# A change to a kernel

A Trainium2 kernel in raw Bass. Each change is traced through the code before it is run; then its result is given, and at the end why.

## The inputs

From the reference program:

~~~python
D_MODEL = 1024
BATCH = 1
SEQ = 1024
DEPTH = 2
DEC_BATCH = 8
DEC_SEQ = 16
PAST_LEN = 256
CHUNK = 64
HEAD_DIM = 64
D_MIX = D_MODEL
D_CONV = D_MIX // 4
CONV_WIDTH = 3
D_ATTN = D_MIX // 2
ATTN_HEADS = D_ATTN // HEAD_DIM
KV_HEADS = 2
GQA_GROUP = ATTN_HEADS // KV_HEADS
D_KV = KV_HEADS * HEAD_DIM
WINDOW = 128
WIN_CHUNKS = WINDOW // CHUNK
ROPE_DIM = HEAD_DIM // 4
ROPE_THETA = 500000.0
D_GMLP = D_MIX // 4
GMLP_HEADS = D_GMLP // HEAD_DIM
GMLP_CHUNK = 128
D_FF = 4 * D_MODEL
D_IN_PROJ = 3 * D_CONV + D_ATTN + 2 * D_KV + 2 * D_GMLP
EPS = 1e-6
kernel_name = "hymba_style_streaming_conv_swa_gmlp"
_drawn_inputs = setup_inputs
def setup_inputs(seed: int = 0) -> dict:
    key = jax.random.key(seed)
    ks = jax.random.split(key, 20)
    f32 = jnp.float32
    def nrm(k, shape, s):
        return jax.random.normal(k, shape, f32) * s
    w_buf = min(WINDOW, PAST_LEN)
    return {
        "x_prompt": nrm(ks[0], (BATCH, SEQ, D_MODEL), 1.0),
        "x_sample": nrm(ks[1], (DEC_BATCH, DEC_SEQ, D_MODEL), 1.0),
        "cache_conv": nrm(ks[2], (DEPTH, DEC_BATCH, CONV_WIDTH - 1, D_CONV), 1.0),
        "cache_k": nrm(ks[3], (DEPTH, DEC_BATCH, w_buf, KV_HEADS, HEAD_DIM), 1.0),
        "cache_v": nrm(ks[4], (DEPTH, DEC_BATCH, w_buf, KV_HEADS, HEAD_DIM), 1.0),
        "w_norm1": 1.0 + nrm(ks[5], (DEPTH, D_MODEL), 0.02),
        "w_in": nrm(ks[6], (DEPTH, D_MODEL, D_IN_PROJ), D_MODEL ** -0.5),
        "w_conv": nrm(ks[7], (DEPTH, CONV_WIDTH, D_CONV), CONV_WIDTH ** -0.5),
        "attn_sinks": nrm(ks[8], (DEPTH, ATTN_HEADS), 1.0),
        "gmlp_ln_g": 1.0 + nrm(ks[9], (DEPTH, D_GMLP), 0.02),
        "gmlp_ln_b": nrm(ks[10], (DEPTH, D_GMLP), 0.02),
        "w_spatial": nrm(ks[11], (DEPTH, GMLP_HEADS, GMLP_CHUNK, GMLP_CHUNK), GMLP_CHUNK ** -0.5),
        "b_spatial": 1.0 + nrm(ks[12], (DEPTH, GMLP_HEADS, GMLP_CHUNK), 0.1),
        "w_group_norm": 1.0 + nrm(ks[13], (DEPTH, D_MIX), 0.02),
        "w_out": nrm(ks[14], (DEPTH, D_MIX, D_MODEL), D_MIX ** -0.5),
        "w_norm2": 1.0 + nrm(ks[15], (DEPTH, D_MODEL), 0.02),
        "w_ff1": nrm(ks[16], (DEPTH, D_MODEL, D_FF), D_MODEL ** -0.5),
        "w_ff2": nrm(ks[17], (DEPTH, D_FF, D_MODEL), D_FF ** -0.5),
        "w_norm_final": 1.0 + nrm(ks[18], (D_MODEL,), 0.02),
    }
def setup_inputs(seed=0):
    import zlib
    import numpy as np
    out = dict(_drawn_inputs(seed))
    spreads = {}
    factors = {'attn_sinks': 6.944,
     'gmlp_ln_g': 21.339,
     'gmlp_ln_b': 20.396,
     'w_group_norm': 2.885,
     'w_norm2': 2.678,
     'w_norm_final': 24.488}
    for name, (base, spread) in spreads.items():
        noise = np.random.default_rng([zlib.crc32(name.encode()), seed]).standard_normal(out[name].shape)
        drawn = base * np.exp(spread * noise) if base else spread * noise
        out[name] = __import__('jax').numpy.asarray(drawn.astype(out[name].dtype))
    for name, factor in factors.items():
        out[name] = (out[name] * factor).astype(out[name].dtype)
    return out
~~~

## The kernel

This version passes the check below. Parts that the changes do not touch are left out, as marked.

~~~python
from contextlib import ExitStack
import numpy as np
import concourse.bass as bass
from concourse import mybir
F32 = mybir.dt.float32
F32R = mybir.dt.float32r
ALU = mybir.AluOpType
ACT = mybir.ActivationFunctionType
AX_X = mybir.AxisListType.X
P = 128
D = 1024
SEQ = 1024
DEPTH = 2
DEC_BATCH = 8
# ... lines 15 to 18 left out
HEADS = 8
G4 = 4
# ... lines 21 to 25 left out
TS = T - 1
ROWS = T * P
KD = D // P
GROUPS = 3
GW = ROWS // GROUPS
FB = 16
# ... lines 32 to 35 left out
COL_CONV, COL_Q, COL_KVU, COL_VG = 0, 768, 1280, 1792
U_CONV, U_KVU, U_VG, U_Q, U_OUT, U_FF, U_END = 0, 12, 20, 32, 40, 56, 68
PAD_IDS = range(28, 32)
UNITS = U_END - len(PAD_IDS)
RAW = 4
# ... lines 41 to 46 left out
ROW_OPS = ("P5", "P7", "P6", "P3")
ROW_RAW = ("P1", "P2", "P4")
# ... lines 49 to 54 left out
HG = HR // 2
FORD = ("P1", "P2", "P5", "P6", "P7", "P4", "P3")
# ... lines 57 to 62 left out
def real(i):
    whole, i = divmod(i, U_END)
    return whole * UNITS + i - len([p for p in PAD_IDS if p < i])
class Signal:
    def __init__(self, nc, ctx, name, plan, now, by=1, primed=None):
        self.base = 0 if primed is None else 1
        self.sem = ctx.enter_context(nc.semaphore(name))
        self.plan = plan.setdefault(name, {})
        self.now, self.by, self.n, self.seen = now, by, 0, {}
        plan.setdefault("all", []).append(self)
        if primed is not None:
            primed.append(self.sem)
    def tick(self, key=None):
        if self.now["l"] == 0:
            self.n += self.by
            self.seen[key] = self.n
        return self.sem, self.by
    def at(self, key):
        n = self.plan.get(key, self.by)
        return self.sem, self.now["l"] * self.plan.get("total", self.by) + n + self.base
    def before(self, key):
        assert self.base
        return self.sem, self.now["l"] * self.plan.get(key, self.by) + self.base
class Primed:
    def __init__(self, nc, ctx, name, primed):
        self.sem = ctx.enter_context(nc.semaphore(name))
        primed.append(self.sem)
    def count(self, n):
        return self.sem, n + 1
def program(nc, io, plan):
# ... lines 93 to 96 left out
    with ExitStack() as ctx:
        cursor = [16512]
        def place(name, shape, dt=F32, at=None):
            size = int(np.prod(shape[1:])) * 4
            if at is None:
                at = cursor[0]
                cursor[0] += (size + 15) // 16 * 16
            return nc.alloc_sbuf_tensor_at(name, shape, dt, offset=at, align_bytes=16)
# ... lines 105 to 107 left out
        hTh, hTl = h_all[:, 0], h_all[:, 1]
# ... lines 109 to 111 left out
        u_sb = place("u_sb", [P, T, 256], at=base_u)
        kT = place("kT", [P, ROWS], at=base_u + 9216)
        v_sb = place("v_sb", [P, T, P], at=base_u + 13824)
        yc = place("yc", [P, 2, ROWS], at=base_u + 18432)
        base_c = base_u + 27648
        aT = place("aT", [P, ROWS], at=base_c)
# ... lines 118 to 124 stand in the diff
        wl = place("w_lo", [P, 8, 512], F32R)
        raw = place("w_raw", [P, RAW, 512])
        base_n = cursor[0]
        xn = place("xn", [P, 2, D])
        gN = place("gN", [P, D])
        S = place("S", [P, 2, HEADS * P], at=base_n)
        pT = place("pT", [P, HEADS * P], at=base_n + 8192)
        wnat = place("wnat", [P, 4, P], at=base_n)
        kc = place("kc", [P, 4, P], at=base_n + 2048)
# ... lines 134 to 140 stand in the diff
        base_r = cursor[0]
        cursor[0] += 6144
        base_h = base_u - 2 * KD * ROWS * 4
        ring_all = place("ring_all", [P, 2, KD, ROWS], F32R, at=base_h)
        b_all = place("b_all", [P, 2, KD, ROWS], at=base_h)
        z_all = place("z_all", [P, 2, KD, ROWS], F32R, at=base_h)
        s1 = place("s1", [P, 2, 4, HR], F32R, at=base_n)
# ... lines 148 to 167 left out
        part = [place(f"part{p}", [P, 512], at=base_u + 2048 * p) for p in range(HALF)]
# ... lines 169 to 175 left out
        ident = place("ident", [P, P])
        cosb = place("cosb", [P, T, ROPE])
        sinb = place("sinb", [P, T, ROPE])
        base_l = cursor[0]
# ... lines 180 to 189 stand in the diff
        ccT = place("ccT", [P, 2, 16])
        ones = place("ones", [P, HEADS])
        nhalf = place("nhalf", [P, 4])
        rtA = place("rtA", [P, HEADS, ROPE])
# ... lines 194 to 209 left out
        ps = ctx.enter_context(nc.psum_tensor("ps", [P, 8, 512], F32))
        ff_ops = nc.dram_tensor("ff_ops", [DEPTH, len(ROW_OPS), FB, P, 2, 512], F32).ap()
        ff_raw = nc.dram_tensor("ff_raw", [DEPTH, len(ROW_RAW), FB, P, 512], F32).ap()
        x_kept = nc.dram_tensor("x_kept", [DEPTH, T, P, D], F32).ap()
        ff_last = nc.dram_tensor("ff_last", [DEPTH, FB, P, 2, 2, P], F32).ap()
        now = {"l": 0}
        primed = []
        def sig(name, by=1, primed=None):
            return Signal(nc, ctx, name, plan, now, by, primed)
        def plain(name):
            return ctx.enter_context(nc.semaphore(name))
# ... lines 221 to 226 left out
        w_hi_done = plain("w_hi_done")
        w_ready = Primed(nc, ctx, "w_ready", primed)
# ... lines 229 to 251 left out
        layer_in = sig("layer_in", 16)
        g1_in = sig("g1_in", 16)
        g2_in = sig("g2_in", 16)
        mid_in = sig("mid_in", 16)
        diag_in = sig("diag_in", 16)
        vs_in = sig("vs_in", 16)
        conv_sent = sig("conv_sent", 16)
        outs = sig("outs", 16)
        norm_ss, norm_ms, norm_r, xn_ready = sig("norm_ss"), sig("norm_ms"), sig("norm_r"), sig("xn_ready", primed=primed)
        norm_T, norm_hi, norm_lo = sig("norm_T", primed=primed), sig("norm_hi"), sig("norm_lo")
        conv_full, a_done, z_done, yc_done = sig("conv_full"), sig("a_done"), sig("z_done"), sig("yc_done")
        cc_T, cc_done, zst_T, zst_out = sig("cc_T"), sig("cc_done"), sig("zst_T"), sig("zst_out")
        kvu_full, kn_raw, kvu_done = sig("kvu_full"), sig("kn_raw"), sig("kvu_done")
        k_rot, kT_full, kT_done = sig("k_rot"), sig("kT_full"), sig("kT_done")
# ... lines 266 to 279 stand in the diff
        next_ss, next_ms, next_r = plain("next_ss"), plain("next_ms"), plain("next_r")
        fin_in, fin_y = plain("fin_in"), plain("fin_y")
        fin_out = plain("fin_out")
        block = ctx.enter_context(nc.Block())
        def tile(t):
            return slice(t * P, (t + 1) * P)
# ... lines 286 to 342 left out
        def raw_landed(n):
            first = real(U_OUT + 8)
            halves = len([u for u in range(first, min(n + 1, first + 8)) if u % RAW == n % RAW])
            return 16 * (now["l"] * (UNITS // RAW + 8 // RAW) + n // RAW + 1 + halves)
        def released(i):
            return w_used.count(now["l"] * UNITS + real(i + 1))
        def first_splits(t):
            return {2: (0,), 3: (1,), 5: (2,), 7: (3,)}.get(t, ())
# ... lines 351 to 356 stand in the diff
            for t in tiles:
                src = x_prompt[0, tile(t), :] if t < TS else x_sample.rearrange("b s d -> (b s) d")
                engine.dma_start(x[:, t, :], src).then_inc(x_in[t], 16)
        @block.sync
        def _(sp):
            load_x(sp, (0,))
            sp.dma_start(gN[:], w_norm1[0:1, :].broadcast_to([P, D])).then_inc(*g1_in.tick(None))
# ... lines 364 to 368 left out
            def load(dst, src, signal, key=None):
                sp.dma_start(dst, src, allow_slow_non_contiguous=True).then_inc(*signal.tick(key))
            def unit(n, shift, dst, src):
                l, s = now["l"], n % RAW
                if isinstance(shift, int) and n < RAW:
                    sp.wait_ge(*w_ready.count(l * (UNITS + n - RAW + 1)))
                else:
                    sp.wait_ge(*w_ready.count(l * UNITS + shift + (n - RAW + 1)))
                sp.dma_start(dst, src).then_inc(raw_in[s], 16)
# ... lines 378 to 416 left out
            def load_ring(n):
# ... lines 418 to 420 left out
                if kind_of(n) in ROW_RAW:
                    src = ff_raw[now["l"], ROW_RAW.index(kind_of(n)), grp * HALF:(grp + 1) * HALF]
                    sp.dma_start(ring[n % 4][:, :, 1, :].bitcast(F32), src.rearrange("j p n -> p j n")).then_inc(
                        ring_in[n % 4], 16)
                    return
                src = ff_ops[now["l"], ROW_OPS.index(kind_of(n)), grp * HALF:(grp + 1) * HALF]
                for h in range(2):
                    sp.dma_start(ring[n % 4][:, :, h, :].bitcast(F32),
                                 src[:, :, h, :].rearrange("j p n -> p j n")).then_inc(ring_in[n % 4], 16)
            def f_units(b):
                if b == CB:
                    sp.wait_ge(*w_ready.count((now["l"] + 1) * UNITS))
                else:
                    sp.wait_ge(f_lo, fop(b - 1, len(FORD) - 1))
                for j in range(4):
                    c, hk = divmod(j, 2)
                    k0, c0 = now["l"] * KD + 4 * hk, (2 * b + c) * P
                    sp.dma_start(raw[:, j, :].rearrange("p (k e) -> p k e", k=4),
                                 ff1_k[bass.ds(k0, 4), :, bass.ds(c0, P)].rearrange("k p e -> p k e")).then_inc(
# ... lines 440 to 447 left out
            def load_last(grp):
                src = ff_last[now["l"], grp * HALF:(grp + 1) * HALF]
                sp.dma_start(ring_all[:, 0, 4:8, HR:HR + 512].bitcast(F32),
                             src.rearrange("j p h c n -> p j (h c n)")).then_inc(last_landed, 16)
            for l in range(DEPTH):
                now["l"] = l
                for cb in range(6):
                    if cb == 4:
# ... lines 456 to 462 stand in the diff
                                 cache_k[l, b, CHUNK:2 * CHUNK].rearrange("r h d -> r (h d)"), mid_in, "last")
                    col = COL_CONV + (cb % 3) * 256 + (cb // 3) * P
                    for hk in range(2):
                        cols_unit(2 * cb + hk, 0, in_k, l * KD + 4 * hk, col)
                def in_units(first, col, cols):
                    for k in range(KD):
                        rows_unit(real(first + k), 0, in_rows, l * D + k * P, col, cols)
# ... lines 470 to 478 left out
                sp.wait_ge(*mixed_full.at(TS))
# ... lines 480 to 484 left out
                for part in range(2):
                    for n in range(2):
                        for j in range(4):
                            i = real(U_OUT + 8 * part + 4 * n + j)
                            cols = slice(n * 512, n * 512 + 512)
                            s = i % RAW
                            if part == 1:
                                r0 = l * D + 256 + HD * j
                                unit(i, 0, raw[0:HD, s, :], out_rows[bass.ds(r0, HD), cols])
                                sp.dma_start(raw[HD:P, s, :], out_rows[bass.ds(r0 + HD * G4, HD), cols]).then_inc(
# ... lines 495 to 514 left out
                last = FB - 1
                sp.wait_ge(f_lo, fop(last, 6))
# ... lines 517 to 520 left out
                sp.wait_ge(f_used, fop(last, 2))
# ... lines 522 to 525 left out
                sp.wait_ge(f_used, fop(last, 5))
                load_last(0)
                load_w2(b21, "b21", 0, 1, 0)
                sp.wait_ge(f_used, fop(last, 6))
# ... lines 530 to 567 left out
        def _(pool):
            for sem in primed:
                pool.nop(nofuse=True).then_inc(sem, 1)
            nc.gpsimd.memset(ident[:], 0.0).then_inc(ident_set, 1)
            nc.gpsimd.memset(ones[:], 1.0).then_inc(const_set, 1)
# ... lines 573 to 578 left out
            def load(dst, src, signal, key=None):
                pool.dma_start(dst, src, allow_slow_non_contiguous=True).then_inc(*signal.tick(key))
            def powers():
                for t in range(T):
                    pool.wait_ge(*norm_ss.at(t))
                    here()
                    nc.gpsimd.tensor_scalar(ms[:, t:t + 1], ss[:, t:t + 1], 1.0 / D, EPS, ALU.mult,
                                            ALU.add).then_inc(*norm_ms.tick(t))
# ... lines 587 to 589 left out
            def next_powers(layers):
                for k, t in enumerate(final_order(layers)):
                    pool.wait_ge(next_ss, layers * T + k + 1)
                    here()
                    nc.gpsimd.tensor_scalar(ms[:, t:t + 1], ss[:, t:t + 1], 1.0 / D, EPS, ALU.mult,
                                            ALU.add).then_inc(next_ms, 1)
# ... lines 596 to 600 left out
            for l in range(DEPTH):
                now["l"] = l
                pool.wait_ge(*mix_lo.before(TS))
                here()
                if l > 0:
                    pool.wait_ge(last_sent, 16 * l * FB)
                for c in range(2):
# ... lines 608 to 613 stand in the diff
                         layer_in)
                load(lng[:], ln_g[bass.ds(l, 1), :].broadcast_to([P, 256]), layer_in)
                load(lnb[:], ln_b[bass.ds(l, 1), :].broadcast_to([P, 256]), layer_in)
                load(bsp[:, 0, :], b_spatial[l].rearrange("g p -> p g"), layer_in)
                load(sink[:, 0, :], sinks[bass.ds(l, 1), :].broadcast_to([P, HEADS]), layer_in)
                for b in range(DEC_BATCH):
                    load(bsp[16 * b:16 * b + 16, 1, :],
                         b_spatial[l, :, 0:16].rearrange("g p -> p g"), layer_in)
# ... lines 622 to 634 left out
                for t in range(T):
                    pool.wait_ge(*mv_done.at(t))
                    here()
                    nc.gpsimd.tensor_scalar(ve[:, t % 2:t % 2 + 1], mv[:, t % 2, 1:2], 1.0, EPS, ALU.mult,
                                            ALU.add).then_inc(*ve_done.tick(t))
# ... lines 640 to 642 left out
                pool.wait_ge(*vn_ready.at(TS))
# ... lines 644 to 649 left out
                pool.wait_ge(*pv_full.at(TS))
# ... lines 651 to 653 left out
                if l == DEPTH - 1:
                    pool.wait_ge(pair_done, pair_count(STAGES - 4, HALF - 1))
                    pool.dma_start(gN[:], w_final.rearrange("(a d) -> a d", a=1).broadcast_to([P, D])).then_inc(fin_in, 16)
                next_powers(l + 1)
            pool.wait_ge(*conv_sent.at("last"))
            pool.wait_ge(*outs.at("last"))
        @block.scalar
        def _(act):
            def split(ids, cols=512):
                for i in ids:
                    l, n = now["l"], real(i)
                    act.wait_ge(raw_in[n % RAW], raw_landed(n))
# ... lines 666 to 673 stand in the diff
                    act.wait_ge(*norm_T.at((2, t - 2)))
                else:
                    act.wait_ge(*pT_full.at(TS))
                nc.scalar.activation(xn[:, t % 2, :], x[:, t, :], ACT.Square,
# ... lines 678 to 693 left out
            def norm_high(w, t):
                for h, bank in enumerate(norm_banks(w, t)):
                    act.wait_ge(*norm_T.at((w, t)))
                    nc.scalar.activation(hTh[:, 4 * h:4 * h + 4, tile(t)],
                                         ps[:, bank, :].rearrange("p (k n) -> p k n", k=4),
                                         ACT.Copy).then_inc(*norm_hi.tick((w, t, h)))
            def relu_part(c, g):
# ... lines 701 to 708 left out
                nc.scalar.activation(q[:, s, g * GW:(g + 1) * GW], ps[:, 3 * (c % 2) + g, 0:GW],
                                     ACT.Relu).then_inc(relu_done.sem, 1)
            def square_part(c, g):
                act.wait_ge(*relu_done.count(now["l"] * 2 * CB * GROUPS + h_count(c, g)))
# ... lines 713 to 732 left out
            def rows_high(b, ks):
                l = now["l"]
                parts = row_parts(b)
                for k in ks:
# ... lines 737 to 740 left out
                    nc.scalar.activation(row_op[:, o % 3, 0, :], parts[name], ACT.Copy).then_inc(row_hi, 1)
            def last_high(b):
# ... lines 743 to 745 left out
                nc.scalar.activation(last_op[:, 0], q[:, first:first + 2, SEQ:], ACT.Copy).then_inc(last_hi, 1)
# ... lines 747 to 798 left out
            def ring_high(n):
                if kind_of(n) in ROW_RAW:
                    act.wait_ge(*ring_landed(n))
                    for j in range(HALF):
                        nc.scalar.activation(ring[n % 4][:, j, 0, :], ring[n % 4][:, j, 1, :].bitcast(F32),
                                             ACT.Copy).then_inc(ring_hi, 1)
            def copy_part(n, p):
# ... lines 806 to 813 left out
                nc.scalar.activation(part[p][:], ps[:, pair_bank(n, p), :], ACT.Copy).then_inc(part_set, 1)
            act.wait_ge(const_set, 1)
            nc.scalar.activation(es[:], ones[:], ACT.Square).then_inc(tables_in, 1)
# ... lines 817 to 820 left out
            for l in range(DEPTH):
# ... lines 822 to 833 left out
                nc.scalar.activation(ccT[:], ps[:, 7, 0:32].rearrange("p (c n) -> p c n", c=2),
                                     ACT.Copy).then_inc(*cc_done.tick())
                def conv_a(c):
                    for g in range(GROUPS):
# ... lines 838 to 840 left out
                        nc.scalar.activation(aT[:, g * GW:(g + 1) * GW], ps[:, (4, 0)[(3 * c) % 2] + g, 0:GW],
                                             ACT.Copy).then_inc(*a_done.tick((c, g)))
                def conv_state(c):
                    act.wait_ge(*zst_T.at(c))
                    nc.scalar.activation(cp_out[:, c * P:(c + 1) * P], ps[0:2, 7, 0:P], ACT.Copy).then_inc(
                        *zst_out.tick((c, 0)))
                    nc.scalar.activation(cs_out[:, :, c * P:(c + 1) * P],
                                         ps[0:DEC_BATCH, 7, P:3 * P].rearrange("b (j n) -> b j n", j=2), ACT.Copy).then_inc(
# ... lines 849 to 855 left out
                for t in range(T + 1):
                    if t < T:
# ... lines 858 to 865 left out
                        nc.scalar.activation(kn[:, t % 2, :], bank[:, 0:P], ACT.Copy).then_inc(*kn_raw.tick(t))
                        nc.scalar.activation(v_sb[:, t, :], bank[:, P:2 * P], ACT.Copy).then_inc(
                            *kvu_done.tick((t, "v")))
                        nc.scalar.activation(u_sb[:, t, :], bank[:, 2 * P:512], ACT.Gelu).then_inc(*kvu_done.tick(t))
                    if t == 1:
                        conv_state(1)
                    if t >= 1:
                        act.wait_ge(*kT_full.at(t - 1))
                        nc.scalar.activation(kT[:, tile(t - 1)], ps[:, 6 + (t - 1) % 2, 0:P],
                                             ACT.Copy).then_inc(*kT_done.tick(t - 1))
                    if t == TS:
                        split(range(U_VG + 4, U_VG + 8), 256)
                def gate_rows(t):
                    act.wait_ge(*(vg_full.at(t) if t < TS else released(U_VG + 7)))
                    if t >= 2:
# ... lines 881 to 891 stand in the diff
                    if t >= 1:
                        act.wait_ge(*qT_full.at(t - 1))
                    nc.scalar.activation(qn[:].rearrange("p (h g d) -> p g h d", h=G4, g=2),
                                         ps[:, 0, :].rearrange("p (g h d) -> p g h d", g=2, h=G4),
                                         ACT.Copy).then_inc(*qn_raw.tick(t))
                for i in range(TS):
                    gate_rows(i)
                    if i == 0:
                        act.wait_ge(*prep_T.at("ws"))
                        bank = ps[:, 4, :].rearrange("p (g n) -> p g n", g=4)
                        nc.scalar.activation(wsT[0:64], bank[0:64], ACT.Copy).then_inc(*ws_done.tick("a"))
                        nc.scalar.activation(wsT[64:128, :, 64:128], bank[64:128, :, 64:128],
                                             ACT.Copy).then_inc(*ws_done.tick("act"))
                        act.wait_ge(*prep_T.at("kc"))
                        nc.scalar.activation(kcT[:], ps[:, 5, :], ACT.Copy).then_inc(*kc_done.tick())
# ... lines 907 to 922 left out
                def copy_qT(t):
# ... lines 924 to 926 left out
                    src = ps[:, 2, :]
                    if t < TS:
                        nc.scalar.activation(qT[:], src, ACT.Copy).then_inc(*qT_done.tick(t))
                    else:
                        sv = src.rearrange("p (h b q) -> p b h q", h=G4, b=DEC_BATCH)
                        dv = qT[:].rearrange("p (b h q) -> p b h q", b=DEC_BATCH, h=G4)
                        nc.scalar.activation(dv, sv, ACT.Copy).then_inc(*qT_done.tick(t))
                for i in range(T + 4):
# ... lines 935 to 940 left out
                    if 1 <= i <= T:
# ... lines 942 to 944 left out
                        nc.scalar.activation(S[:, t % 2, 0:w], S[:, t % 2, 0:w], ACT.Exp, scale=SC).then_inc(
                            *exp_done.tick((t, 0)))
                        nc.scalar.activation(es[:], sd[:], ACT.Exp, scale=SC).then_inc(*exp_done.tick(t))
                    if i == TS:
                        copy_qT(TS)
                    if i == T + 1:
                        split(range(U_OUT + 4, U_OUT + 8))
# ... lines 952 to 970 stand in the diff
                        if t >= 1:
                            act.wait_ge(*pv_full.at(t - 1))
                        else:
                            act.wait_ge(*outs.at("last"))
                        n = P if t < TS else KEYS_S
                        nc.scalar.activation(pT[0:n, 0:512], ps[0:n, 5, :], ACT.Copy)
                        nc.scalar.activation(pT[0:n, 512:1024], ps[0:n, 6, :], ACT.Copy).then_inc(*pT_done.tick(t))
                split(range(U_OUT + 8, U_OUT + 16))
# ... lines 979 to 1073 left out
        def _(dve):
            steps = [0]
            def link(ins):
                steps[0] += 1
# ... lines 1078 to 1090 stand in the diff
                    dve.wait_ge(*(norm_T.at((1, t - 2)) if t >= 2 else norm_T.before((2, TS))))
                else:
                    dve.wait_ge(*norm_r.at(t))
                dve.wait_ge(*(g1_in if w == 1 else g2_in).at(None))
                V.scalar_tensor_tensor(xn[:, t % 2, :], x[:, t, :], rs[:, t:t + 1], gN[:], ALU.mult,
                                       ALU.mult).then_inc(*xn_ready.tick((w, t)))
            def norm_low(w, t):
                for h, bank in enumerate(norm_banks(w, t)):
                    dve.wait_ge(*norm_hi.at((w, t, h)))
                    V.tensor_tensor(hTl[:, 4 * h:4 * h + 4, tile(t)],
                                    ps[:, bank, :].rearrange("p (k n) -> p k n", k=4),
                                    hTh[:, 4 * h:4 * h + 4, tile(t)].bitcast(F32),
                                    ALU.subtract).then_inc(*norm_lo.tick((w, t, h)))
            def rotate(src, heads, t, done):
# ... lines 1105 to 1111 left out
                V.tensor_tensor(v[:, :, 0:16], rtA[:, 0:heads, :], rtB[:, 0:heads, :], ALU.add).then_inc(*done.tick(t))
                dve.wait_ge(*done.at(t))
            zs = zT[:, 2 + SEQ:].rearrange("p (b n) -> p b n", b=DEC_BATCH)
            def conv_z(c):
# ... lines 1116 to 1122 left out
                for g in range(GROUPS):
# ... lines 1124 to 1128 left out
                    last = V.tensor_tensor(zT[:, 2 + g * GW:2 + g * GW + n], bank[:, 0:n],
                                           aT[:, g * GW:g * GW + n], ALU.mult)
                    if g == GROUPS - 1:
                        last = V.tensor_tensor(zs[:, :, 2:], bank[:, n:GW].rearrange("p (b q) -> p b q", b=DEC_BATCH),
                                               aT[:, SEQ:].rearrange("p (b q) -> p b q", b=DEC_BATCH), ALU.mult)
                    last.then_inc(*z_done.tick((c, g)))
            def conv_taps(c):
                dve.wait_ge(*z_done.at((c, GROUPS - 1)))
                dve.wait_ge(*layer_in.at("last"))
# ... lines 1138 to 1143 left out
            def conv_gate(c):
                for g in range(GROUPS):
                    cb = 3 * c + 2
                    dve.wait_ge(*(conv_full.at((cb, g)) if g < GROUPS - 1 else released(2 * cb + 1)))
                    V.tensor_tensor(yc[:, c, g * GW:(g + 1) * GW], ps[:, (4, 0)[cb % 2] + g, 0:GW],
                                    aT[:, g * GW:(g + 1) * GW], ALU.mult).then_inc(*yc_done.tick((c, g)))
# ... lines 1150 to 1156 left out
            def softmax_max(t):
# ... lines 1158 to 1166 left out
                elif t == 1:
                    dve.wait_ge(*conv_sent.at("last"))
                V.tensor_tensor(s_view(t, w), v, by_head(mx[:], w), ALU.subtract)
                V.tensor_tensor(sd[:], sink[:, kind, :], mx[:], ALU.subtract).then_inc(*s_sub.tick(t))
            def softmax_norm(t):
                w = P if t < TS else KEYS_S
                dve.wait_ge(*exp_done.at(t))
                link(V.tensor_reduce(den[:].rearrange("p (b h) -> p b h", b=2), s_view(t, w), AX_X, ALU.add))
# ... lines 1175 to 1188 stand in the diff
                if t < TS:
                    V.tensor_copy(vmix[0:64, :], v_sb[0:64, t, :])
                    if t == 0:
                        ins = V.memset(vmix[64:128, :], 0.0)
                    else:
                        ins = V.tensor_copy(vmix[64:128, :], v_sb[64:128, t - 1, :])
# ... lines 1195 to 1205 stand in the diff
                if ready is not None:
                    dve.wait_ge(*out_acc.at(ready))
                xv = x[:, t, n * 512:n * 512 + 512]
                V.scalar_tensor_tensor(xv, ps[:, (0, 2)[q % 2], :], rG[:, t, grp:grp + 1], xv, ALU.mult,
                                       ALU.add).then_inc(*out_acc.tick(q))
            def add_sides(n, t):
                q = side_index(n, t, 0)
                add_rows(n, t, q, 0, U_OUT + 4 * n + 1, q - 1 if q else None)
# ... lines 1214 to 1216 left out
            def final_rows(k):
# ... lines 1218 to 1223 left out
                V.scalar_tensor_tensor(y_rows[k], x[:, t, :].rearrange("p (k n) -> p k n", k=2), rs[:, t:t + 1],
                                       gN[:].rearrange("p (k n) -> p k n", k=2), ALU.mult, ALU.mult).then_inc(fin_y, 1)
# ... lines 1226 to 1245 left out
            def rows_low(b, ks):
                parts = row_parts(b)
                for k in ks:
                    o = row_number(b, k)
                    dve.wait_ge(row_hi, row_count(b, k))
                    V.tensor_tensor(row_op[:, o % 3, 1, :], parts[ROW_OPS[k]], row_op[:, o % 3, 0, :].bitcast(F32),
                                    ALU.subtract).then_inc(row_lo, 1)
            def last_low(b):
                dve.wait_ge(last_hi, now["l"] * FB + b + 1)
                first = (2 * b) % 4
                V.tensor_tensor(last_op[:, 1], q[:, first:first + 2, SEQ:], last_op[:, 0].bitcast(F32),
                                ALU.subtract).then_inc(last_lo, 1)
# ... lines 1258 to 1282 left out
            def f_low(b, kind):
                slot = fslot(b, FORD.index(kind))
# ... lines 1285 to 1416 left out
            def add_eighth(grp, nh):
# ... lines 1418 to 1422 left out
                V.tensor_tensor(xv, ps[:, 2 + nh, :], xv, ALU.add).then_inc(e_added, 1)
            dve.wait_ge(const_set, 2)
            for l in range(DEPTH):
# ... lines 1426 to 1463 left out
                def gate_norm(t):
                    row = vn[:, t % 2, :]
                    dve.wait_ge(*rln_done.at(t))
                    link(V.scalar_tensor_tensor(row, row, mv[:, t % 2, 0:1], lng[:], ALU.subtract, ALU.mult))
                    V.scalar_tensor_tensor(row, row, rln[:, t % 2:t % 2 + 1], lnb[:], ALU.mult,
                                           ALU.add).then_inc(*vn_ready.tick(t))
                def gate_mix(t):
# ... lines 1471 to 1484 stand in the diff
                        gate_norm(i - 1)
                    if i >= 2:
                        gate_mix(i - 2)
# ... lines 1488 to 1496 left out
                def group_scale(t):
                    dve.wait_ge(*ssm_full.at(t))
                    V.tensor_scalar(sg[:, t, 0:1], ps[:, 1, 0:1], 1.0 / 256, EPS, ALU.mult, ALU.add)
                    V.tensor_scalar(sg[:, t, 1:2], ps[:, 1, 1:2], 1.0 / 512, EPS, ALU.mult, ALU.add)
                    V.tensor_scalar(sg[:, t, 2:3], ssG[:, t:t + 1], 1.0 / 256, EPS, ALU.mult,
                                    ALU.add).then_inc(*sg_done.tick(t))
                for i in range(T):
                    if i == TS:
                        split(range(U_OUT, U_OUT + 4))
                    dve.wait_ge(*qn_raw.at(i))
# ... lines 1507 to 1514 stand in the diff
                        softmax_norm(i - 1)
                    if i >= 3:
# ... lines 1517 to 1542 stand in the diff
                for t in range(T):
                    add_sides(1, t)
                    if 1 <= t <= 4:
                        split([U_OUT + 8 + t - 1])
                for t in range(T):
                    add_attn(0, t)
                    if 1 <= t <= 4:
                        split([U_OUT + 12 + t - 1])
# ... lines 1551 to 1696 left out
        def _(pe):
# ... lines 1698 to 1759 left out
            def spatial_mix(t):
# ... lines 1761 to 1765 left out
                if t == TS:
                    pe.wait_ge(*diag_in.at("last"))
                pe.wait_ge(*vn_ready.at(t))
                if t >= 2:
                    pe.wait_ge(*yg_ready.at(t - 2))
# ... lines 1771 to 1773 left out
                ins.then_inc(*mixed_full.tick(t))
            def gated_turn(t):
                pe.wait_ge(*yg_ready.at(t))
                pe.wait_ge(*(ygT_done.at(t - 2) if t >= 2 else kT_done.at(TS - t)))
                pe.transpose(ps[:, 6 + t % 2, 0:P], u_sb[:, t, 0:P], ident[:])
                pe.transpose(ps[:, 6 + t % 2, P:2 * P], u_sb[:, t, P:2 * P], ident[:]).then_inc(*ygT_full.tick(t))
# ... lines 1780 to 1786 left out
            def scores(t):
# ... lines 1788 to 1794 left out
                k0 = t * P
# ... lines 1796 to 1826 left out
                                       S[:, t % 2, h * n:(h + 1) * n], ident[:])
                ins.then_inc(*pT_full.tick(t))
            def values(t):
                pe.wait_ge(*pT_done.at(t))
                if t < TS:
# ... lines 1832 to 1837 stand in the diff
                pv = pT[:].rearrange("p (g h n) -> p g h n", g=2, h=G4)
                if t < TS:
                    for g in range(2):
                        rows = slice(64 * g, 64 * g + 64)
# ... lines 1842 to 1844 left out
                else:
                    pe.wait_ge(*vs_in.at("last"))
                    for b in range(DEC_BATCH):
                        for g in range(2):
                            rows = slice(64 * g, 64 * g + 64)
                            ins = pe.matmul(out[rows, :, 16 * b:16 * b + 16], vs[0:KEYS_S, b, rows],
# ... lines 1851 to 1863 stand in the diff
                    pe.wait_ge(*out_acc.at(q - 2))
                else:
                    pe.wait_ge(*(qn_raw, qT_done)[q].at(TS))
                return ps[:, (0, 2)[q % 2], :]
            def side_rows(n, t):
                if n == 0:
                    pe.wait_ge(*mix_lo.at(t))
# ... lines 1871 to 1880 left out
            def ff1(b, groups=range(GROUPS), chunks=(0, 1)):
                l = now["l"]
                for cc in chunks:
                    c = 2 * b + cc
                    for g in groups:
                        if c >= 2:
                            pe.wait_ge(*relu_done.count(l * 2 * CB * GROUPS + h_count(c - 2, g)))
# ... lines 1888 to 1890 left out
            def ff1_by_depth(b):
                l, i0 = now["l"], ids_of_w1(b)
                for k in range(KD):
                    for cc in range(2):
# ... lines 1895 to 1898 left out
                        for g in range(GROUPS):
                            if k == 0:
                                pe.wait_ge(*relu_done.count(l * 2 * CB * GROUPS + h_count(2 * b + cc - 2, g)))
                            cols = slice(g * GW, (g + 1) * GW)
# ... lines 1903 to 1906 left out
                        if k % 4 == 3:
                            ins.then_inc(w_used.sem, 1)
            def ff1_product(b, i):
                kind, slot = FORD[i], fslot(b, i)
                if b == CB:
# ... lines 1912 to 1914 left out
                    if kind == "P2":
                        pe.wait_ge(*relu_done.count((now["l"] + 1) * 2 * CB * GROUPS))
# ... lines 1917 to 1928 left out
                for g in range(2):
                    cols = slice(g * HG, (g + 1) * HG)
# ... lines 1931 to 2163 left out
~~~

## The check

Each version is built for the chip and then run in the instruction-level simulator with its race detector on. The run must end, and the outputs must be finite and agree with the reference within bounds. A version can fail by a data race, a semaphore race, a deadlock, NaN or inf, wrong values, a read of memory that it has not written, or a refusal by the build. The simulator fills memory that was never written with NaN and refuses most reads of bytes that still belong to an earlier tile. The race detector takes semaphore waits and drains, with what follows from them, as order. Queue order serves between TensorE's matmuls and transposes, except in the row-tile case below; on another engine it does not order a compute instruction's write after an earlier compute instruction's read, whatever the distance. It also counts as data races, when nothing orders them, two engines on one PSUM bank and 32-partition quadrant, reads included; two matmuls from different row tiles of one tiling mode into one bank and quadrant; and two Pool instructions in which different Q7 cores both read or both write the same 16 partitions, the cores being counted from each operand's start partition. A wait on an engine's compute instruction covers its earlier compute instructions. Most reads of SBUF or PSUM bytes last written under another tensor's name are refused, padding included.

## Change 1, to the kernel above

~~~diff
--- before.py
+++ after.py
@@ -118,7 +118,6 @@
         zT = place("zT", [P, 2 + SEQ + DEC_BATCH * (2 + DEC_SEQ)], at=base_c + 4608)
         qn = place("qn", [P, 512], at=base_c)
         qT = place("qT", [P, G4 * P], at=base_c + 2048)
-        yat = place("yat", [P, G4, P], at=base_c + 4096)
         sq6 = place("sq6", [P, 6, P], at=base_c + 6144)
         cursor[0] = base_c + 9312
         wh = place("w_hi", [P, 8, 512], F32R)
@@ -134,7 +133,6 @@
         ccin = place("ccin", [16, 256], at=base_n + 4096)
         cs_out = place("cs_out", [DEC_BATCH, 2, 256], at=base_n + 5120)
         cp_out = place("cp_out", [2, 256], at=base_n + 4096)
-        gG = place("gG", [P, 256], at=base_n + 7168)
         kn = place("kn", [P, 2, P], at=base_n + 8192)
         vn = place("vn", [P, 2, 256], at=base_n + 9216)
         yg = place("yg", [P, 256], at=base_n + 11264)
@@ -180,10 +178,9 @@
         lng = place("lng", [P, 256])
         lnb = place("lnb", [P, 256])
         last_op = place("last_op", [P, 2, 2, P], F32R, at=base_l)
-        ycg = place("ycg", [P, 2, P], at=base_l)
         vmix = place("vmix", [P, P], at=base_l + 1024)
         wcT = place("wcT", [P, 2, 3])
-        gcT = place("gcT", [P, 6])
+        gcT = place("gcT", [P, KD])
         bsp = place("bsp", [P, 2, 4])
         sink = place("sink", [P, 2, HEADS])
         sink1 = place("sink1", [P, 1])
@@ -266,14 +263,14 @@
         prep_T, ws_done, kc_done, ws_zero = sig("prep_T"), sig("ws_done"), sig("kc_done"), sig("ws_zero")
         vg_full, vg_done, mv_done, ve_done, rln_done = (sig("vg_full"), sig("vg_done"), sig("mv_done"),
                                                         sig("ve_done"), sig("rln_done"))
-        vn_ready, mixed_full, y_raw, ssg_done = sig("vn_ready"), sig("mixed_full"), sig("y_raw"), sig("ssg_done")
+        vn_ready, mixed_full, ssg_done = sig("vn_ready"), sig("mixed_full"), sig("ssg_done")
         yg_ready, ygT_full, ygT_done = sig("yg_ready"), sig("ygT_full"), sig("ygT_done")
         q_full, qn_raw, q_rot, qT_full, qT_done = (sig("q_full"), sig("qn_raw"), sig("q_rot"), sig("qT_full"),
                                                    sig("qT_done"))
         sc_full, s_sub, exp_done, p_ready = sig("sc_full"), sig("s_sub"), sig("exp_done"), sig("p_ready")
         pT_full, pT_done, vmix_set = sig("pT_full"), sig("pT_done"), sig("vmix_set")
-        pv_full, yat_done, sq_done, mix_hi, mix_lo = (sig("pv_full"), sig("yat_done"), sig("sq_done"),
-                                                      sig("mix_hi"), sig("mix_lo", primed=primed))
+        pv_full, sq_done, sq_sum = sig("pv_full"), sig("sq_done"), sig("sq_sum")
+        mix_hi, mix_lo = sig("mix_hi"), sig("mix_lo", primed=primed)
         ssm_full, sg_done, rg_done = sig("ssm_full"), sig("sg_done"), sig("rg_done")
         out_full, out_acc = sig("out_full"), sig("out_acc")
         dve_step = plain("dve_step")
@@ -351,6 +348,12 @@
         def norm_banks(w, t):
             first = (0, 2)[t % 2] if w == 1 else (6, 4)[t % 2]
             return first, first + 1
+        def gain_of(i):
+            if not U_OUT <= i < U_OUT + 16:
+                return None
+            part, j = (i - U_OUT) // 8, (i - U_OUT) % 4
+            k = 2 + j if part else (0, 1, 6, 7)[j]
+            return gcT[:, k:k + 1]
         def ids_of_w1(b):
             return U_FF + 4 * b
         def load_x(engine, tiles):
@@ -456,7 +459,6 @@
                         sp.wait_ge(*norm_T.at((1, TS)))
                         sp.nop(nofuse=True)
                         load(ccin[:], cache_conv[l].rearrange("b j c -> (b j) c"), mid_in)
-                        load(gG[:], w_group[bass.ds(l, 1), 768:1024].broadcast_to([P, 256]), mid_in)
                         load(wnat[:], w_spatial[l].rearrange("g i j -> i g j"), mid_in)
                         for b in range(DEC_BATCH):
                             load(kc[64 * (b % 2):64 * (b % 2) + 64, b // 2, :],
@@ -608,6 +610,8 @@
                     load(wcT[:, c, :], w_conv[l, :, c * P:(c + 1) * P].rearrange("j p -> p j"),
                          layer_in)
                     load(gcT[:, c:c + 1], w_group[bass.ds(l, 1), c * P:(c + 1) * P].rearrange("l p -> p l"), layer_in)
+                    load(gcT[:, 6 + c:7 + c], w_group[bass.ds(l, 1), 768 + c * P:768 + (c + 1) * P].rearrange("l p -> p l"),
+                         layer_in)
                 for g in range(2):
                     load(gcT[64 * g:64 * g + 64, 2:6],
                          w_group[bass.ds(l, 1), 256 + 256 * g:512 + 256 * g].rearrange("l (h d) -> d (l h)", d=HD),
@@ -666,8 +670,14 @@
                     act.wait_ge(*w_used.count(slot_free(i, l)))
                     if l > 0 and i < 8:
                         act.wait_ge(pair_done, l * PAIRS - (HALF if i < 4 else 0))
-                    nc.scalar.activation(wh[:, i % 8, 0:cols], raw[:, n % RAW, 0:cols],
-                                         ACT.Copy).then_inc(w_hi_done, 1)
+                    gain = gain_of(i)
+                    if gain is None:
+                        nc.scalar.activation(wh[:, i % 8, 0:cols], raw[:, n % RAW, 0:cols],
+                                             ACT.Copy).then_inc(w_hi_done, 1)
+                    else:
+                        act.wait_ge(*layer_in.at("last"))
+                        nc.scalar.activation(wh[:, i % 8, :], raw[:, n % RAW, :], ACT.Copy,
+                                             scale=gain).then_inc(w_hi_done, 1)
             def norm_sum(t):
                 act.wait_ge(*out_acc.at(attn_index(1, t)))
                 if t >= 2:
@@ -881,11 +891,12 @@
                         act.wait_ge(*mixed_full.at(t - 2))
                     nc.scalar.activation(vn[:, t % 2, :], ps[:, t % 2, 0:256], ACT.Gelu).then_inc(*vg_done.tick(t))
                 def gate_square(t):
-                    act.wait_ge(*y_raw.at(t))
-                    nc.scalar.activation(sq6[:, 0:2, :], yg[:].rearrange("p (c n) -> p c n", c=2), ACT.Square,
+                    act.wait_ge(*yg_ready.at(t))
+                    nc.scalar.activation(sq6[:, 0:2, :], u_sb[:, t, :].rearrange("p (c n) -> p c n", c=2), ACT.Square,
                                          accum_out=ssG[:, t:t + 1]).then_inc(*ssg_done.tick(t))
                 def gated_back(t):
                     act.wait_ge(*ygT_full.at(t))
+                    act.wait_ge(*ssg_done.at(t))
                     nc.scalar.activation(u_sb[:, t, :], ps[:, 6 + t % 2, 0:256], ACT.Copy).then_inc(*ygT_done.tick(t))
                 def copy_q(t):
                     act.wait_ge(*(q_full.at(t) if t < TS else released(U_Q + 7)))
@@ -952,19 +963,17 @@
                     if 3 <= i <= T + 2:
                         t = i - 3
                         act.wait_ge(*pv_full.at(t))
-                        if t >= 1:
-                            act.wait_ge(*ssm_full.at(t - 1))
-                        nc.scalar.activation(sq6[:, 0:2, :], yc[:, :, tile(t)], ACT.Square).then_inc(
-                            *sq_done.tick((t, 0)))
-                        act.wait_ge(*yat_done.at(t))
-                        nc.scalar.activation(sq6[:, 2:6, :], ps[:, 7, :].rearrange("p (h n) -> p h n", h=G4),
-                                             ACT.Square).then_inc(*sq_done.tick(t))
-                        act.wait_ge(*yat_done.at(t))
-                        nc.scalar.activation(hTh[:, 0:2, tile(t)], ycg[:], ACT.Copy).then_inc(*mix_hi.tick((t, 0)))
-                        nc.scalar.activation(hTh[:, 2:6, tile(t)], yat[:], ACT.Copy).then_inc(*mix_hi.tick((t, 1)))
+                        nc.scalar.activation(hTh[:, 0:2, tile(t)], yc[:, :, tile(t)], ACT.Copy)
+                        nc.scalar.activation(hTh[:, 2:6, tile(t)], ps[:, 7, :].rearrange("p (h n) -> p h n", h=G4),
+                                             ACT.Copy)
                         nc.scalar.activation(hTh[:, 6:8, tile(t)],
                                              u_sb[:, t, :].rearrange("p (c n) -> p c n", c=2),
                                              ACT.Copy).then_inc(*mix_hi.tick(t))
+                        if t >= 1:
+                            act.wait_ge(*ssm_full.at(t - 1))
+                        nc.scalar.activation(sq6[:, 0:2, :], yc[:, :, tile(t)], ACT.Square)
+                        nc.scalar.activation(sq6[:, 2:6, :], ps[:, 7, :].rearrange("p (h n) -> p h n", h=G4),
+                                             ACT.Square).then_inc(*sq_done.tick(t))
                     if 2 <= i <= T + 1:
                         t = i - 2
                         act.wait_ge(*pT_full.at(t))
@@ -1078,13 +1087,17 @@
                 ins.then_inc(dve_step, 1)
                 dve.wait_ge(dve_step, steps[0])
             V = nc.vector
-            def lo_unit(n, slot, count, cols=512):
+            def lo_unit(n, slot, count, cols, gain):
                 dve.wait_ge(w_hi_done, count)
-                V.tensor_tensor(wl[:, slot, 0:cols], raw[:, n % RAW, 0:cols], wh[:, slot, 0:cols].bitcast(F32),
-                                ALU.subtract).then_inc(w_ready.sem, 1)
+                if gain is None:
+                    V.tensor_tensor(wl[:, slot, 0:cols], raw[:, n % RAW, 0:cols], wh[:, slot, 0:cols].bitcast(F32),
+                                    ALU.subtract).then_inc(w_ready.sem, 1)
+                else:
+                    V.scalar_tensor_tensor(wl[:, slot, :], raw[:, n % RAW, :], gain, wh[:, slot, :].bitcast(F32),
+                                           ALU.mult, ALU.subtract).then_inc(w_ready.sem, 1)
             def split(ids, cols=512):
                 for i in ids:
-                    lo_unit(real(i), i % 8, now["l"] * UNITS + real(i) + 1, cols)
+                    lo_unit(real(i), i % 8, now["l"] * UNITS + real(i) + 1, cols, gain_of(i))
             def normalise(w, t):
                 if w == 1:
                     dve.wait_ge(next_r, now["l"] * T + t + 1)
@@ -1175,14 +1188,6 @@
                 link(V.tensor_tensor(den[:], den[:], es[:], ALU.add))
                 link(V.reciprocal(den[:], den[:]))
                 V.tensor_tensor(s_view(t, w), s_view(t, w), by_head(den[:], w), ALU.mult).then_inc(*p_ready.tick(t))
-            def mixed_rows(t):
-                dve.wait_ge(*pv_full.at(t))
-                if t >= 1:
-                    dve.wait_ge(*mix_lo.at(t - 1))
-                V.tensor_tensor(yat[:], ps[:, 7, :].rearrange("p (h n) -> p h n", h=G4),
-                                gcT[:, 2:6].unsqueeze(2).broadcast_to([P, G4, P]), ALU.mult)
-                V.tensor_tensor(ycg[:], yc[:, :, tile(t)], gcT[:, 0:2].unsqueeze(2).broadcast_to([P, 2, P]),
-                                ALU.mult).then_inc(*yat_done.tick(t))
             def value_rows(t):
                 if t >= 1:
                     dve.wait_ge(*pv_full.at(t - 1))
@@ -1195,11 +1200,16 @@
                     ins.then_inc(*vmix_set.tick(t))
             def mixed_low(t):
                 dve.wait_ge(*mix_hi.at(t))
-                for k0, k1, src in ((0, 2, ycg[:]), (2, 6, yat[:]),
+                for k0, k1, src in ((0, 2, yc[:, :, tile(t)]), (2, 6, ps[:, 7, :].rearrange("p (h n) -> p h n", h=G4)),
                                     (6, 8, u_sb[:, t, :].rearrange("p (c n) -> p c n", c=2))):
                     last = V.tensor_tensor(hTl[:, k0:k1, tile(t)], src, hTh[:, k0:k1, tile(t)].bitcast(F32),
                                            ALU.subtract)
                 last.then_inc(*mix_lo.tick(t))
+            def square_sums(t):
+                dve.wait_ge(*sq_done.at(t))
+                V.tensor_tensor(sq6[:, 0, :], sq6[:, 0, :], sq6[:, 1, :], ALU.add)
+                link(V.tensor_tensor(sq6[:, 2:4, :], sq6[:, 2:4, :], sq6[:, 4:6, :], ALU.add))
+                V.tensor_tensor(sq6[:, 2, :], sq6[:, 2, :], sq6[:, 3, :], ALU.add).then_inc(*sq_sum.tick(t))
             def add_rows(n, t, q, grp, unit, ready):
                 dve.wait_ge(*(out_full.at(q) if t < TS else released(unit)))
                 dve.wait_ge(*rg_done.at(t))
@@ -1471,14 +1481,11 @@
                     kind = 0 if t < TS else 1
                     dve.wait_ge(*mixed_full.at(t))
                     if t >= 1:
-                        dve.wait_ge(*ssg_done.at(t - 1))
                         dve.wait_ge(*yg_ready.at(t - 1))
                     link(V.tensor_tensor(yg[:].rearrange("p (g d) -> p g d", g=4),
                                          ps[:, 2 + t % 2, 0:256].rearrange("p (g d) -> p g d", g=4),
                                          bsp[:, kind, :].unsqueeze(2).broadcast_to([P, 4, HD]), ALU.add))
-                    V.tensor_tensor(yg[:], yg[:], u_sb[:, t, :], ALU.mult).then_inc(*y_raw.tick(t))
-                    dve.wait_ge(*y_raw.at(t))
-                    V.tensor_tensor(u_sb[:, t, :], yg[:], gG[:], ALU.mult).then_inc(*yg_ready.tick(t))
+                    V.tensor_tensor(u_sb[:, t, :], yg[:], u_sb[:, t, :], ALU.mult).then_inc(*yg_ready.tick(t))
                 for i in range(TS):
                     gate_moments(i)
                     if i >= 1:
@@ -1507,8 +1514,6 @@
                     rotate(qn[:], HEADS, i, q_rot)
                     if i >= 1:
                         softmax_max(i - 1)
-                    if i >= 3:
-                        mixed_rows(i - 3)
                     if i >= 2:
                         value_rows(i - 2)
                     if i >= 1:
@@ -1517,26 +1522,28 @@
                         mixed_low(i - 3)
                     if i >= 4:
                         group_scale(i - 4)
+                    if i >= 3:
+                        square_sums(i - 3)
                 add_sides(0, 0)
                 softmax_max(TS)
                 add_sides(0, 1)
-                mixed_rows(TS - 2)
                 value_rows(TS - 1)
                 add_sides(0, 2)
                 group_scale(TS - 3)
                 softmax_norm(TS)
                 add_sides(0, 3)
                 mixed_low(TS - 2)
-                mixed_rows(TS - 1)
+                square_sums(TS - 2)
                 add_sides(0, 4)
                 mixed_low(TS - 1)
                 group_scale(TS - 2)
+                square_sums(TS - 1)
                 add_sides(0, 5)
-                mixed_rows(TS)
                 group_scale(TS - 1)
                 split(range(U_OUT + 4, U_OUT + 8))
                 add_sides(0, 6)
                 mixed_low(TS)
+                square_sums(TS)
                 add_sides(0, 7)
                 group_scale(TS)
                 add_sides(0, TS)
@@ -1832,6 +1839,7 @@
                     pe.wait_ge(*vmix_set.at(t))
                 if t >= 1:
                     pe.wait_ge(*sq_done.at(t - 1))
+                    pe.wait_ge(*mix_lo.at(t - 1))
                 else:
                     pe.wait_ge(*ygT_done.at(TS - 1))
                 out = ps[:, 7, :].rearrange("p (h n) -> p h n", h=G4)
@@ -1851,13 +1859,11 @@
                                             pT[0:KEYS_S, b * P + 64 * g:b * P + 64 * g + 64], start=True, stop=True)
                 ins.then_inc(*pv_full.tick(t))
             def group_sums(t):
-                pe.wait_ge(*sq_done.at(t))
+                pe.wait_ge(*sq_sum.at(t))
                 if t >= 1:
                     pe.wait_ge(*sg_done.at(t - 1))
-                for col, ks in ((0, range(0, 2)), (1, range(2, 6))):
-                    for k in ks:
-                        ins = pe.matmul(ps[:, 1, col:col + 1], sq6[:, k, :], ones[:, 0:1], start=k == ks[0],
-                                        stop=k == ks[-1])
+                pe.matmul(ps[:, 1, 0:1], sq6[:, 0, :], ones[:, 0:1], start=True, stop=True)
+                ins = pe.matmul(ps[:, 1, 1:2], sq6[:, 2, :], ones[:, 0:1], start=True, stop=True)
                 ins.then_inc(*ssm_full.tick(t))
             def out_bank(q):
                 if q >= 2:
~~~

### Trace

1. The hunks.
- `yat`, `gG`, `ycg` removed; `gcT` grows from [P, 6] to [P, 8].
- `y_raw` and `yat_done` removed; `sq_sum` added.
- `gain_of(i)` picks a `gcT` column for out-projection units 40 to 55.
- The `gG` load leaves `mid_in`; two loads into `gcT[:, 6:8]` join `layer_in`.
- ScalarE `split` scales `wh` by the gain; `gate_square` reads `u_sb` after `yg_ready`; `gated_back` waits on `ssg_done`.
- ScalarE mix block: copies `yc`, bank 7 and `u_sb` into `hTh`, ticks `mix_hi`, then squares `yc` and bank 7 into `sq6` and ticks `sq_done`.
- VectorE: `lo_unit` takes the gain; `mixed_rows` removed; `mixed_low` reads `yc` and bank 7; `square_sums` added; `gate_mix` writes `u_sb` in place.
- TensorE: `values(t)` waits on `mix_lo(t-1)`; `group_sums` waits on `sq_sum` and runs two single matmuls into bank 1.

2. Do the gain columns match the weight rows? For part 1, unit j holds rows 256 + 64j on partitions 0-63 and 512 + 64j on 64-127. `gcT[64g:64g+64, 2+h]` holds `w_group[256 + 256g + 64h + d]`. With k = 2 + j, g = 0 gives 256 + 64j + d and g = 1 gives 512 + 64j + d, so they agree. For i = 48, j = 0, k = 2; for i = 55, j = 3, k = 5. For part 0, k = (0, 1, 6, 7)[j], meaning rows 0, 128, 768, 896; columns 6 and 7 are loaded from 768 + 128c. The part 0 load lines are left out. All eight columns are written under the name `gcT` by loads on `layer_in`.

3. Is the gain read ordered after its load? ScalarE has `act.wait_ge(*layer_in.at("last"))`. VectorE's `lo_unit` waits on `w_hi_done`, which follows that wait. The two new loads tick key None inside the `c` loop, and counts come from `plan`, so they shift together. The next layer's loads wait on `mix_lo.before(TS)` and `last_sent`; the latter belongs to the feed-forward phase, after the out splits. The operand is a [P, 1] fp32 SBUF pointer, legal as ScalarE scale and VectorE scalar. `raw`, `wh` and the gain all start at partition 0.

4. The gate path. `gate_mix` writes `u_sb[:, t, :]` and ticks `yg_ready(t)`. Its rewrite of `yg` waits on `yg_ready(t-1)`, which covers the last read of `yg`. The dropped `ssg_done(t-1)` wait guarded ScalarE's read of `yg`, and that read is gone. `gate_square` reads `u_sb[:, t]` after `yg_ready(t)`. `gated_back` overwrites it after `ygT_full(t)` (TensorE's reads) and the new `ssg_done(t)` (ScalarE's own read). A hang would need `gated_back(t)` issued before `gate_square(t)`; the call order is left out.

5. Waits lost with `mixed_rows`: VectorE's `pv_full(t)` and `mix_lo(t-1)`, and ScalarE's two `yat_done(t)` waits. The first `yat_done` wait stood right before ScalarE's Square of `ps[:, 7, :]`. `yat_done(t)` ticked after VectorE's only read of bank 7, so the two engines took turns on that bank. Does anything keep them apart now?

6. ScalarE's stream at t = 0 (i = 3):
 a. wait `pv_full(0)`
 b. Copy `yc` to `hTh[:, 0:2]`
 c. Copy `ps[:, 7, :]` to `hTh[:, 2:6]`
 d. Copy `u_sb` to `hTh[:, 6:8]`, `.then_inc(*mix_hi.tick(t))`
 e. no `ssm_full` wait, since t = 0
 f. Square `yc` to `sq6[:, 0:2]`
 g. Square `ps[:, 7, :]` to `sq6[:, 2:6]`, `.then_inc(*sq_done.tick(t))`
VectorE's `mixed_low(0)` has one wait, `dve.wait_ge(*mix_hi.at(t))`, value 1 in layer 0. Its second instruction, (k0, k1) = (2, 6), reads `ps[:, 7, :]` on all 128 partitions. That read is ordered after d, and therefore after c, but g comes after d.

7. Is VectorE's read ordered after g? VectorE's waits before `mixed_low(0)` at i = 3 include `qn_raw(3)` and `exp_done(2)` in `softmax_norm(2)`. In ScalarE's loop over i, the Exp block (`1 <= i <= T`) is printed before the mix block. Its tile index is left out. With t = i - 1, `exp_done(2)` ticks in trip 3, ahead of step a. The first printed VectorE wait on `sq_done(0)` is in `square_sums(0)`, issued after `mixed_low(0)`. One line between `softmax_norm` and `mixed_low` is `if i >= 3:`, with no wait. The left-out part of `softmax_max(2)` cannot wait on the removed or new signals, since the diff does not touch it. `qn_raw(3)` ticks in `copy_q`, whose call sits in the left-out start of the trip; a tick after g of the same trip is not shown.

8. Is g ordered after VectorE's read? That needs ScalarE to wait on `mix_lo(0)` or something following it, between d and g. At t = 0 there is no wait there. For a middle trip, t = 4, the wait is `ssm_full(3)`. It follows `sq_sum(3)` and `sg_done(2)`, both issued on VectorE in trip i = 6, before `mixed_low(4)` in trip 7. It gives no order against `mixed_low(4)`. For t = TS, `ssm_full(TS-1)` follows `square_sums(TS-1)`, also issued before `mixed_low(TS)`. So ScalarE's read g and VectorE's read of bank 7 are unordered on all four quadrants in each of these trips. The Trainium skill, "PSUM — Partial Sum Buffer", states that a ScalarE read and a VectorE read on one bank and quadrant collide, and the check counts this pair as a data race.

9. Bank 7 against TensorE: `values(t)` waits on `sq_done(t-1)` for ScalarE's reads and the new `mix_lo(t-1)` for VectorE's. That side is closed. No cycle arises from the direct waits: `mix_lo(t-1)` needs `mix_hi(t-1)`, and ScalarE's mix block waits only on `pv_full(t-1)` before that tick.

10. `square_sums`: the first add writes `sq6[:, 0]`, the second `sq6[:, 2:4]`, which are disjoint. `link` orders the third add after the second. `sq_sum` covers all three. ScalarE's next write of `sq6` waits on `ssm_full(t-1)`, which follows `sq_sum(t-1)`. A cycle? `ssm_full(t-1)` needs `sq_sum(t-1)` and `sg_done(t-2)`, from VectorE trip t+2, while ScalarE waits in its trip t+3. VectorE's trip t+2 needs only ScalarE work up to `sq_done(t-1)` in trip t+2. TensorE's call order is left out.

11. `group_sums`: two single matmuls with `start=True` write columns 0 and 1 of bank 1. The second start clears written-bits and leaves data, so column 0 survives, and neither accumulates. `group_scale` reads after `ssm_full`. In `mixed_low` the subtraction takes one PSUM input and one SBUF input, which is legal.

12. Weighing. The index mapping, operand legality, `sq6` reuse and the TensorE side of bank 7 close on printed lines. The finding of steps 6 to 8 does not close: the `yat_done` wait that separated the two readers of bank 7 is gone and nothing printed replaces it. The lack of order holds on every schedule and is met first at layer 0, tile 0. A hang at `gated_back` is only a possibility resting on unseen call order. The forecast is a data race on PSUM bank 7 between ScalarE's Square and VectorE's `mixed_low`.

Verdict before the run: it fails with a data race (chance of passing: 4 in 100).

### Result

The version failed with a data race.

~~~text
PsumBankConflict: PSUM bank conflict (core 0): DVE READ(ps) and the earlier Activation READ(ps) both use PSUM bank 7, partitions 0-31, and nothing orders them: the earlier instruction is Activation instruction #167 and engine DVE is only synchronized with Activation instructions through #165.
Prior Instruction I-2205 : ACT Activation out=[dt.float32@sq6_61_set+256:[[768, 128], [1, 512]]] in=[dt.float32@ps_set+3584:[[4096, 128], [1, 512]], 0, 1, 0] func=ActivationFunctionType.Square  update:S[sq_done]++1
Current Instruction I-6415 : DVE TensorTensor out=[dt.float32r@h_all_50_set+11520:[[18432, 128], [1152, 4], [1, 128]]] in=[dt.float32@ps_set+3584:[[4096, 128], [1, 512]], dt.float32@h_all_50_set+2304:[[18432, 128], [1152, 4], [1, 128]]] op=AluOpType.subtract 
~~~

## Trying a fix

Steps 6 to 8 found it: Activation #167 is the Square of step 6g, while `mix_hi` orders DVE only through #165, the `u_sb` Copy of 6d. `mixed_low` must also wait on `sq_done(t)`; that keeps the early hi copies and the removal of `mixed_rows`.

~~~diff
--- before.py
+++ after.py
@@ -1201,4 +1201,5 @@
             def mixed_low(t):
                 dve.wait_ge(*mix_hi.at(t))
+                dve.wait_ge(*sq_done.at(t))
                 for k0, k1, src in ((0, 2, yc[:, :, tile(t)]), (2, 6, ps[:, 7, :].rearrange("p (h n) -> p h n", h=G4)),
                                     (6, 8, u_sb[:, t, :].rearrange("p (c n) -> p c n", c=2))):
~~~

`sq_done(t)` ticks on the bank 7 Square, so both ScalarE reads precede VectorE's. It also puts that Square before `mix_lo(t)` for later users. The new wait needs `ssm_full(t-1)`, hence `sq_sum(t-1)` and `sg_done(t-2)`; VectorE issues both before `mixed_low(t)`, in the loop and in the tail. The unseen call orders, of `group_sums` against the side products and of `gated_back` against `gate_square`, remain a deadlock risk. A pass is the likelier outcome. Chance of passing: 80 in 100.

The patched version passed the check.

The run confirms the cure in the simulator, on every layer and tile; the patched version was not run on a chip. It also shows that neither call order named in the forecast deadlocks. The patch keeps the whole change. It gives up the overlap of `mixed_low(t)` with both Squares of tile t, and holds its `yc` and `u_sb` subtractions too, which needed no such wait. The `mix_hi` wait above it is now redundant, since `sq_done(t)` ticks later on ScalarE.

## Why change 1 failed

Two engines may not use one PSUM bank and 32-partition quadrant unordered, reads included: the check says so, and so does the Trainium skill ("PSUM — Partial Sum Buffer"). The page reports `PSUM_COLLISION` and mostly wrong read data, so on a chip the results could be wrong when the reads overlap (not run). Before the change `act.wait_ge(*yat_done.at(t))` held the Square of bank 7 behind VectorE's only read of it.

The trace in hindsight. The forecast before the first run was right. Steps 5 to 8 decided it: step 5 found the lost `yat_done` wait, step 6 placed the Square after the `mix_hi` tick, and steps 7 and 8 tested both orders. Step 12 counts the index mapping as closed on printed lines, although step 2 had found the part 0 load lines left out. Step 7 rested on left-out lines (the Exp block's tile index, the call of `copy_q`); the message's "only synchronized" clause settles that none of them orders the pair. Steps 2, 4 and 10 left load lines and call orders open. The patched version keeps the gain mapping, the `ssg_done` wait in `gated_back`, and `square_sums` with `group_sums`, so its simulator run closes the mapping doubt and the possible hang.

To carry over. When a change moves or removes accesses to a PSUM bank that two engines use, or the waits between them, list every access to that bank, reads included. For each pair on different engines in the same 32-partition quadrant, check that one access is ordered before the other, in either direction. A tick placed ahead of a later read does not cover that read; some other wait must then order it, such as one that holds it until the other engine has finished.
